# Scatter of expert results to per-pair DRAM rows in the mixture-of-experts stage

A Trainium2 kernel in raw Bass, reviewed for correctness before it was run.

## The reference

~~~python
import math
import jax
import jax.numpy as jnp
from jax import lax
import numpy as np
D_MODEL = 1024
BATCH = 1
SEQ = 512
DEPTH = 1
DEC_BATCH = 8
DEC_SEQ = 8
PAST_LEN = 2048
PAGE_SIZE = 128
SSM_WIDTH = D_MODEL // 2
SSM_GROUP = 16
SSM_GROUPS = SSM_WIDTH // SSM_GROUP
SSM_STATE = 64
DT_MIN = 0.001
DT_MAX = 0.1
SWA_HEADS = 8
SWA_KV_HEADS = 2
SWA_REP = SWA_HEADS // SWA_KV_HEADS
SWA_HEAD_DIM = 64
SWA_WIDTH = SWA_HEADS * SWA_HEAD_DIM
SWA_KV_WIDTH = SWA_KV_HEADS * SWA_HEAD_DIM
WINDOW = 128
REL_BUCKETS = 32
REL_MAX_DIST = 128
MEM_TOKENS = 256
MEM_HEADS = 4
MEM_HEAD_DIM = 128
MEM_WIDTH = MEM_HEADS * MEM_HEAD_DIM
N_BRANCHES = 3
IN_SPLITS = (SSM_WIDTH, SWA_WIDTH, SWA_KV_WIDTH, SWA_KV_WIDTH, MEM_WIDTH)
IN_COLS = sum(IN_SPLITS) + N_BRANCHES * D_MODEL
N_EXPERT_GROUPS = 4
EXPERTS_PER_GROUP = 8
N_EXPERTS = N_EXPERT_GROUPS * EXPERTS_PER_GROUP
TOP_K_IN_GROUP = 2
D_EXPERT = D_MODEL // 4
EPS = 1e-6
NEG_INF = -1e30
kernel_name = 'hybrid_s5_swa_sink_memx_hmoe_step'
def rmsnorm(x, g):
    xf = x.astype(jnp.float32)
    xf = xf * lax.rsqrt(jnp.mean(xf * xf, axis=-1, keepdims=True) + EPS)
    return xf.astype(x.dtype) * g
def _ssm_combine(e1, e2):
    a1r, a1i, b1r, b1i = e1
    a2r, a2i, b2r, b2i = e2
    return (a2r * a1r - a2i * a1i,
            a2r * a1i + a2i * a1r,
            a2r * b1r - a2i * b1i + b2r,
            a2r * b1i + a2i * b1r + b2i)
def s5_scan(u, h0_re, h0_im, lp):
    f32 = jnp.float32
    bsz, t = u.shape[:2]
    uf = u.astype(f32).reshape(bsz, t, SSM_GROUPS, SSM_GROUP)
    lr = lp['lam_re'].astype(f32)
    li = lp['lam_im'].astype(f32)
    dt = jnp.exp(lp['log_dt'].astype(f32))[:, None]
    mag = jnp.exp(lr * dt)
    a_re = mag * jnp.cos(li * dt)
    a_im = mag * jnp.sin(li * dt)
    den = lr * lr + li * li
    f_re = ((a_re - 1.0) * lr + a_im * li) / den
    f_im = (a_im * lr - (a_re - 1.0) * li) / den
    br = lp['bm_re'].astype(f32)
    bi = lp['bm_im'].astype(f32)
    bb_re = f_re[..., None] * br - f_im[..., None] * bi
    bb_im = f_re[..., None] * bi + f_im[..., None] * br
    bu_re = jnp.einsum('btgh,gph->btgp', uf, bb_re)
    bu_im = jnp.einsum('btgh,gph->btgp', uf, bb_im)
    aa_re = jnp.broadcast_to(a_re, bu_re.shape)
    aa_im = jnp.broadcast_to(a_im, bu_im.shape)
    cum_a_re, cum_a_im, cum_b_re, cum_b_im = lax.associative_scan(
        _ssm_combine, (aa_re, aa_im, bu_re, bu_im), axis=1)
    h0r = h0_re.astype(f32)[:, None]
    h0i = h0_im.astype(f32)[:, None]
    h_re = cum_a_re * h0r - cum_a_im * h0i + cum_b_re
    h_im = cum_a_re * h0i + cum_a_im * h0r + cum_b_im
    y = (jnp.einsum('btgp,ghp->btgh', h_re, lp['cm_re'].astype(f32))
         - jnp.einsum('btgp,ghp->btgh', h_im, lp['cm_im'].astype(f32))
         + lp['d_skip'].astype(f32).reshape(SSM_GROUPS, SSM_GROUP) * uf)
    return y.reshape(bsz, t, SSM_WIDTH).astype(u.dtype), h_re[:, -1], h_im[:, -1]
def t5_bucket(dist):
    n = jnp.maximum(dist, 0)
    max_exact = REL_BUCKETS // 2
    nf = jnp.maximum(n, 1).astype(jnp.float32)
    large = max_exact + (jnp.log(nf / max_exact) / math.log(REL_MAX_DIST / max_exact)
                         * (REL_BUCKETS - max_exact)).astype(jnp.int32)
    large = jnp.minimum(large, REL_BUCKETS - 1)
    return jnp.where(n < max_exact, n, large)
def sink_band_attention(q, k, v, kmask, sinks, rel_table):
    f32 = jnp.float32
    tq = q.shape[-3]
    tk = k.shape[-3]
    qg = q.reshape(q.shape[:-2] + (SWA_KV_HEADS, SWA_REP, SWA_HEAD_DIM))
    s = jnp.einsum('...qgrd,...kgd->...grqk', qg, k).astype(f32) * (SWA_HEAD_DIM ** -0.5)
    dist = jnp.arange(tq)[:, None] + WINDOW - jnp.arange(tk)[None, :]
    bias = rel_table[t5_bucket(dist)].astype(f32)
    bias = jnp.moveaxis(bias, -1, 0).reshape(SWA_KV_HEADS, SWA_REP, tq, tk)
    valid = (dist >= 0) & (dist < WINDOW) & kmask
    s = jnp.where(valid, s + bias, NEG_INF)
    sink = sinks.astype(f32).reshape(SWA_KV_HEADS, SWA_REP, 1, 1)
    m = jnp.maximum(jnp.max(s, axis=-1, keepdims=True), sink)
    e = jnp.exp(s - m)
    p = e / (jnp.sum(e, axis=-1, keepdims=True) + jnp.exp(sink - m))
    o = jnp.einsum('...grqk,...kgd->...qgrd', p.astype(v.dtype), v)
    return o.reshape(o.shape[:-3] + (SWA_WIDTH,))
def swa_prompt(q, k, v, sinks, rel_table):
    b, t = q.shape[:2]
    nblk = t // WINDOW
    qb = q.reshape(b, nblk, WINDOW, SWA_HEADS, SWA_HEAD_DIM)
    pad = jnp.zeros((b, WINDOW, SWA_KV_HEADS, SWA_HEAD_DIM), k.dtype)
    kb = jnp.concatenate([pad, k], axis=1).reshape(b, nblk + 1, WINDOW, SWA_KV_HEADS, SWA_HEAD_DIM)
    vb = jnp.concatenate([pad, v], axis=1).reshape(b, nblk + 1, WINDOW, SWA_KV_HEADS, SWA_HEAD_DIM)
    kk = jnp.concatenate([kb[:, :-1], kb[:, 1:]], axis=2)
    vv = jnp.concatenate([vb[:, :-1], vb[:, 1:]], axis=2)
    kpos = jnp.arange(nblk)[:, None] * WINDOW + jnp.arange(2 * WINDOW)[None, :] - WINDOW
    kmask = (kpos >= 0)[:, None, None, None, :]
    o = sink_band_attention(qb, kk, vv, kmask, sinks, rel_table)
    return o.reshape(b, t, SWA_WIDTH)
def mem_project(mem, lp):
    b, n = mem.shape[:2]
    kv = rmsnorm(mem, lp['mem_norm_g']) @ lp['w_mem_kv']
    k, v = jnp.split(kv, 2, axis=-1)
    return (k.reshape(b, n, MEM_HEADS, MEM_HEAD_DIM), v.reshape(b, n, MEM_HEADS, MEM_HEAD_DIM))
def mem_attention(q, k, v):
    s = jnp.einsum('bqhd,bkhd->bhqk', q, k).astype(jnp.float32) * (MEM_HEAD_DIM ** -0.5)
    p = jax.nn.softmax(s, axis=-1).astype(v.dtype)
    o = jnp.einsum('bhqk,bkhd->bqhd', p, v)
    return o.reshape(o.shape[:2] + (MEM_WIDTH,))
def hier_moe(x, lp):
    f32 = jnp.float32
    shp = x.shape
    xt = x.reshape(-1, D_MODEL)
    g_logits = (xt @ lp['w_rg']).astype(f32) + lp['b_rg'].astype(f32)
    g_prob = jax.nn.softmax(g_logits, axis=-1)
    g_w, g_idx = lax.top_k(g_prob, 1)
    e_logits = ((xt @ lp['w_rexp']).astype(f32) + lp['b_rexp'].astype(f32)).reshape(
        -1, N_EXPERT_GROUPS, EXPERTS_PER_GROUP)
    e_in = jnp.einsum('ng,nge->ne', jax.nn.one_hot(g_idx[:, 0], N_EXPERT_GROUPS, dtype=f32), e_logits)
    e_prob = jax.nn.softmax(e_in, axis=-1)
    e_w, e_idx = lax.top_k(e_prob, TOP_K_IN_GROUP)
    w = e_w / jnp.sum(e_w, axis=-1, keepdims=True) * g_w
    expert_id = g_idx * EXPERTS_PER_GROUP + e_idx
    combine = jnp.einsum('nk,nke->ne', w, jax.nn.one_hot(expert_id, N_EXPERTS, dtype=f32)).astype(x.dtype)
    y = jnp.zeros_like(xt)
    for e in range(N_EXPERTS):
        h = jax.nn.silu(xt @ lp['w_e_gate'][e]) * (xt @ lp['w_e_up'][e])
        y = y + combine[:, e:e + 1] * (h @ lp['w_e_down'][e])
    return y.reshape(shp)
def trunk_layer(x, h0_re, h0_im, swa_k_past, swa_v_past, mem_k, mem_v, lp, rel_table):
    b, t = x.shape[:2]
    xn = rmsnorm(x, lp['norm1_g'])
    split_at = [int(i) for i in np.cumsum(IN_SPLITS)]
    u, q, k, v, qm, gates = jnp.split(xn @ lp['w_in'], split_at, axis=-1)
    y_ssm, h_re, h_im = s5_scan(u, h0_re, h0_im, lp)
    z = jax.nn.gelu(y_ssm)
    z = z * jax.nn.sigmoid(z @ lp['w_glu'] + lp['b_glu'])
    q = q.reshape(b, t, SWA_HEADS, SWA_HEAD_DIM)
    k = k.reshape(b, t, SWA_KV_HEADS, SWA_HEAD_DIM)
    v = v.reshape(b, t, SWA_KV_HEADS, SWA_HEAD_DIM)
    if swa_k_past is None:
        o_swa = swa_prompt(q, k, v, lp['sinks'], rel_table)
        k_buf, v_buf = k[:, -WINDOW:], v[:, -WINDOW:]
    else:
        kk = jnp.concatenate([swa_k_past.astype(k.dtype), k], axis=1)
        vv = jnp.concatenate([swa_v_past.astype(v.dtype), v], axis=1)
        o_swa = sink_band_attention(q, kk, vv, True, lp['sinks'], rel_table)
        k_buf, v_buf = kk[:, -WINDOW:], vv[:, -WINDOW:]
    o_mem = mem_attention(qm.reshape(b, t, MEM_HEADS, MEM_HEAD_DIM), mem_k.astype(qm.dtype), mem_v.astype(qm.dtype))
    g = jax.nn.sigmoid(gates.reshape(b, t, N_BRANCHES, D_MODEL))
    merged = (g[:, :, 0] * (z @ lp['w_br_ssm'])
              + g[:, :, 1] * (o_swa @ lp['w_br_swa'])
              + g[:, :, 2] * (o_mem @ lp['w_br_mem']))
    x = x + merged @ lp['w_out']
    x = x + hier_moe(rmsnorm(x, lp['norm2_g']), lp)
    return x, h_re, h_im, k_buf, v_buf
def setup_inputs(seed: int = 0) -> dict:
    key = jax.random.key(seed)
    ks = jax.random.split(key, 38)
    f32 = jnp.float32
    def nrm(i, shape, scale=1.0):
        return jax.random.normal(ks[i], shape, f32) * scale
    n_idx = jnp.arange(SSM_STATE, dtype=f32)
    return {
        'x_prompt': nrm(0, (BATCH, SEQ, D_MODEL)),
        'x_sample': nrm(1, (DEC_BATCH, DEC_SEQ, D_MODEL)),
        'cache_swa_k': nrm(2, (DEPTH, DEC_BATCH, WINDOW, SWA_KV_HEADS, SWA_HEAD_DIM)),
        'cache_swa_v': nrm(3, (DEPTH, DEC_BATCH, WINDOW, SWA_KV_HEADS, SWA_HEAD_DIM)),
        'state_ssm_re': nrm(4, (DEPTH, DEC_BATCH, SSM_GROUPS, SSM_STATE), 0.3),
        'state_ssm_im': nrm(5, (DEPTH, DEC_BATCH, SSM_GROUPS, SSM_STATE), 0.3),
        'cache_mem_k': nrm(6, (DEPTH, DEC_BATCH, MEM_TOKENS, MEM_HEADS, MEM_HEAD_DIM)),
        'cache_mem_v': nrm(7, (DEPTH, DEC_BATCH, MEM_TOKENS, MEM_HEADS, MEM_HEAD_DIM)),
        'mem_prompt': nrm(8, (BATCH, MEM_TOKENS, D_MODEL)),
        'norm1_g': 1.0 + nrm(9, (DEPTH, D_MODEL), 0.01),
        'w_in': nrm(10, (DEPTH, D_MODEL, IN_COLS), D_MODEL ** -0.5),
        'lam_re': -0.5 + nrm(11, (DEPTH, SSM_GROUPS, SSM_STATE), 0.01),
        'lam_im': math.pi * n_idx + nrm(12, (DEPTH, SSM_GROUPS, SSM_STATE), 0.01),
        'log_dt': jax.random.uniform(ks[13], (DEPTH, SSM_GROUPS), f32, math.log(DT_MIN), math.log(DT_MAX)),
        'bm_re': nrm(14, (DEPTH, SSM_GROUPS, SSM_STATE, SSM_GROUP), (2 * SSM_GROUP) ** -0.5),
        'bm_im': nrm(15, (DEPTH, SSM_GROUPS, SSM_STATE, SSM_GROUP), (2 * SSM_GROUP) ** -0.5),
        'cm_re': nrm(16, (DEPTH, SSM_GROUPS, SSM_GROUP, SSM_STATE), (2 * SSM_STATE) ** -0.5),
        'cm_im': nrm(17, (DEPTH, SSM_GROUPS, SSM_GROUP, SSM_STATE), (2 * SSM_STATE) ** -0.5),
        'd_skip': nrm(18, (DEPTH, SSM_WIDTH)),
        'w_glu': nrm(19, (DEPTH, SSM_WIDTH, SSM_WIDTH), SSM_WIDTH ** -0.5),
        'b_glu': nrm(20, (DEPTH, SSM_WIDTH), 0.01),
        'sinks': nrm(21, (DEPTH, SWA_HEADS), 0.5),
        'rel_table': nrm(22, (REL_BUCKETS, SWA_HEADS), 0.1),
        'mem_norm_g': 1.0 + nrm(23, (DEPTH, D_MODEL), 0.01),
        'w_mem_kv': nrm(24, (DEPTH, D_MODEL, 2 * MEM_WIDTH), D_MODEL ** -0.5),
        'w_br_ssm': nrm(25, (DEPTH, SSM_WIDTH, D_MODEL), SSM_WIDTH ** -0.5),
        'w_br_swa': nrm(26, (DEPTH, SWA_WIDTH, D_MODEL), SWA_WIDTH ** -0.5),
        'w_br_mem': nrm(27, (DEPTH, MEM_WIDTH, D_MODEL), MEM_WIDTH ** -0.5),
        'w_out': nrm(28, (DEPTH, D_MODEL, D_MODEL), 0.5 * D_MODEL ** -0.5),
        'norm2_g': 1.0 + nrm(29, (DEPTH, D_MODEL), 0.01),
        'w_rg': nrm(30, (DEPTH, D_MODEL, N_EXPERT_GROUPS), D_MODEL ** -0.5),
        'b_rg': nrm(31, (DEPTH, N_EXPERT_GROUPS), 0.01),
        'w_rexp': nrm(32, (DEPTH, D_MODEL, N_EXPERTS), D_MODEL ** -0.5),
        'b_rexp': nrm(33, (DEPTH, N_EXPERTS), 0.01),
        'w_e_gate': nrm(34, (DEPTH, N_EXPERTS, D_MODEL, D_EXPERT), D_MODEL ** -0.5),
        'w_e_up': nrm(35, (DEPTH, N_EXPERTS, D_MODEL, D_EXPERT), D_MODEL ** -0.5),
        'w_e_down': nrm(36, (DEPTH, N_EXPERTS, D_EXPERT, D_MODEL), D_EXPERT ** -0.5),
        'final_norm_g': 1.0 + nrm(37, (D_MODEL,), 0.01),
    }
def reference(x_prompt, x_sample, cache_swa_k, cache_swa_v, state_ssm_re, state_ssm_im,
              cache_mem_k, cache_mem_v, mem_prompt,
              norm1_g, w_in, lam_re, lam_im, log_dt, bm_re, bm_im, cm_re, cm_im, d_skip,
              w_glu, b_glu, sinks, rel_table, mem_norm_g, w_mem_kv, w_br_ssm, w_br_swa, w_br_mem,
              w_out, norm2_g, w_rg, b_rg, w_rexp, b_rexp, w_e_gate, w_e_up, w_e_down, final_norm_g):
    layer_params = {
        'norm1_g': norm1_g, 'w_in': w_in, 'lam_re': lam_re, 'lam_im': lam_im, 'log_dt': log_dt,
        'bm_re': bm_re, 'bm_im': bm_im, 'cm_re': cm_re, 'cm_im': cm_im, 'd_skip': d_skip,
        'w_glu': w_glu, 'b_glu': b_glu, 'sinks': sinks, 'mem_norm_g': mem_norm_g, 'w_mem_kv': w_mem_kv,
        'w_br_ssm': w_br_ssm, 'w_br_swa': w_br_swa, 'w_br_mem': w_br_mem, 'w_out': w_out,
        'norm2_g': norm2_g, 'w_rg': w_rg, 'b_rg': b_rg, 'w_rexp': w_rexp, 'b_rexp': b_rexp,
        'w_e_gate': w_e_gate, 'w_e_up': w_e_up, 'w_e_down': w_e_down,
    }
    xp, xs = x_prompt, x_sample
    zero_state = jnp.zeros((x_prompt.shape[0], SSM_GROUPS, SSM_STATE), jnp.float32)
    pk, pv, pre, pim, pmk, pmv = [], [], [], [], [], []
    sk, sv, sre, sim = [], [], [], []
    for l in range(DEPTH):
        lp = {name: arr[l] for name, arr in layer_params.items()}
        mk, mv = mem_project(mem_prompt, lp)
        xp, hr, hi, kb, vb = trunk_layer(xp, zero_state, zero_state, None, None, mk, mv, lp, rel_table)
        xs, hrs, his, kbs, vbs = trunk_layer(xs, state_ssm_re[l], state_ssm_im[l], cache_swa_k[l], cache_swa_v[l],
                                             cache_mem_k[l], cache_mem_v[l], lp, rel_table)
        pk.append(kb); pv.append(vb)
        pre.append(hr.astype(x_prompt.dtype)); pim.append(hi.astype(x_prompt.dtype))
        pmk.append(mk); pmv.append(mv)
        sk.append(kbs.astype(cache_swa_k.dtype)); sv.append(vbs.astype(cache_swa_v.dtype))
        sre.append(hrs.astype(state_ssm_re.dtype)); sim.append(his.astype(state_ssm_im.dtype))
    y_prompt = rmsnorm(xp, final_norm_g)
    y_sample = rmsnorm(xs, final_norm_g)
    new_swa_k_prompt = jnp.stack(pk, axis=0)
    new_swa_v_prompt = jnp.stack(pv, axis=0)
    new_ssm_re_prompt = jnp.stack(pre, axis=0)
    new_ssm_im_prompt = jnp.stack(pim, axis=0)
    new_mem_k_prompt = jnp.stack(pmk, axis=0)
    new_mem_v_prompt = jnp.stack(pmv, axis=0)
    new_swa_k_sample = jnp.stack(sk, axis=0)
    new_swa_v_sample = jnp.stack(sv, axis=0)
    new_ssm_re_sample = jnp.stack(sre, axis=0)
    new_ssm_im_sample = jnp.stack(sim, axis=0)
    return (y_prompt, y_sample,
            new_swa_k_prompt, new_swa_v_prompt, new_ssm_re_prompt, new_ssm_im_prompt,
            new_mem_k_prompt, new_mem_v_prompt,
            new_swa_k_sample, new_swa_v_sample, new_ssm_re_sample, new_ssm_im_sample)
_drawn_inputs = setup_inputs
def setup_inputs(seed=0):
    import zlib
    import numpy as np
    out = dict(_drawn_inputs(seed))
    spreads = {}
    factors = {'norm1_g': 5.586,
     'lam_re': 18.287,
     'b_glu': 50.408,
     'sinks': 64.0,
     'rel_table': 3.174,
     'mem_norm_g': 5.826,
     'final_norm_g': 29.466,
     'cm_im': 2.885,
     'norm2_g': 8.0,
     'b_rg': 8.0,
     'b_rexp': 8.0}
    for name, (base, spread) in spreads.items():
        noise = np.random.default_rng([zlib.crc32(name.encode()), seed]).standard_normal(out[name].shape)
        drawn = base * np.exp(spread * noise) if base else spread * noise
        out[name] = jnp.asarray(drawn.astype(out[name].dtype))
    for name, factor in factors.items():
        out[name] = (out[name] * factor).astype(out[name].dtype)
    return out
~~~

## The kernel before

This version passed the check below.

Parts that the change does not touch are left out, as marked.

~~~python
from contextlib import ExitStack
import concourse.bass as bass
from concourse import mybir
F32 = mybir.dt.float32
U32 = mybir.dt.uint32
I32 = mybir.dt.int32
ALU = mybir.AluOpType
ACT = mybir.ActivationFunctionType
AX = mybir.AxisListType.X
P = 128
D = 1024
KT = D // P
NP_, NB, NQ = 512, 8, 8
T = NP_ + NB * NQ
TT = 5
ROWS = [128, 128, 128, 128, 64]
TH = T // 2
G, CH, ST = 32, 16, 64
L = 8
NC = T // L
PC = NP_ // L
MEM, MH = 256, 4
MEM_SCALE = float(128) ** -0.5
SWA_SCALE = 0.125
NE, DE = 32, 256
PAIRS = 2 * T
RB = 64
OVER = 20
BLK = NE + OVER
NPAIR, NPAIR_ALL = NE // 2, BLK // 2
NOROW = 4096
WB = 2048
NBLOCKS = 34
RING = 4
EPS = 1e-6
TWO_PI_A, TWO_PI_B, TWO_PI_C = 6.28125, 0.0019354820251464844, -1.7484555314695172e-07
MAGIC = 12582912.0
O_W = 0
O_X = 8192
O_TH = 12800
O_Z = 17408
O_O = 19712
O_H = O_Z
O_Q = 24320
O_UG = 26624
O_KT = 28928
O_KV = 29504
O_RS, O_EPS, O_KTS = 30784, 30800, 30816
O_ID = 31360
O_ONE = 31488
O_SM = 31616
O_PW = 32640
O_A = 34368
WORDS = 53136
REGIONS = [(0, O_TH), (O_TH, O_A), (O_A, WORDS)]
S_LR, S_LI, S_LD, S_G1, S_GM, S_BG, S_DS, S_SK, S_SS = 0, 32, 64, 96, 104, 112, 116, 148, 156
N_SMALL = 158
S_T = 160
S_A8 = 640
S_SC = 768
S_ST = 896
A_VT, A_Y, A_UC, A_TAIL = O_A, O_A + 4096, O_A + 8704, O_A + 12800
A_US = A_TAIL
A_KS = A_TAIL + 2560
A_S = A_TAIL
SLOTS = PC + NB + 1 + NB
A_ZERO = A_TAIL + 5184
A_UP = A_TAIL
A_XR = [O_A + 1024 * t for t in range(4)] + [O_A + 8704]
O_XG, O_DG = O_O, O_UG
A_MK, A_MV = O_A, O_A + 2048
A_MKV, A_KMT, A_SB, A_SKT = O_A + 4096, O_A + 6144, O_A + 7168, O_A + 7444
A_SC, A_PT, A_BI, A_SV, A_SVN = O_A + 8532, O_A + 10580, O_A + 12628, O_A + 14676, O_A + 15700
A_QZ, A_QS, A_SEL = O_A + 16724, O_A + 17748, O_A + 18004
A_THG = O_A + 8704
O_QM = O_O + 2304
A_WG = O_A
# ... lines 78 to 80 left out
M_R = O_TH + 2416
M_XG, M_XGT = 22528, 24576
M_THE, M_HID, M_HT, M_YO = 26624, 27136, 27648, 28160
M_IDX = 30208
M_JUNK = O_KT
M_GF = M_XG
A_GL = A_TAIL
SLOTS_E = [O_A + 2048 * j for j in range(9)] + [O_SM] + [O_W + 2048 * j for j in (2, 3, 0, 1)]
SLOTS_E += [O_X, O_X + 2048, O_TH]
NSLOT = len(SLOTS_E)
# ... lines 91 to 98 left out
CHUNKS = plan_chunks()
CHUNK_AT = {name: n for n, name in enumerate(CHUNKS)}
N_MAIN = 6 * NPAIR
N_CONST = 372
# ... lines 103 to 106 left out
R_TRI, R_IOTA, R_GRP, R_PF = _take(128), _take(64), _take(32), _take(20)
R_LG, R_GM, R_IX = _take(40 * TT), _take(8 * TT), _take(8 * TT)
R_GX, R_GE, R_EP, R_EM, R_ED = _take(TT), _take(4 * TT), _take(32), _take(8 * TT), _take(TT)
R_EK, R_MK, R_M, R_MC = _take(2 * TT), _take(64 * TT), _take(32 * TT), _take(32 * TT)
R_TM = O_PW + 1024
R_NB, R_RA, R_OB, R_FL, R_OV = _take(96), _take(10), _take(10), _take(10), _take(10)
R_W0, R_W1, R_SS = _take(TT), _take(TT), _take(16)
R_RH, R_EV, R_TB = _take(256), _take(256), _take(64)
R_BV, R_CNT = R_LG, R_TM
# ... lines 116 to 140 left out
EARLY = 4
PIECES = [f"c{d}" for d in range(8)] + [f"g{j}{h}" for j in range(EARLY, EARLY + 3) for h in "ab"]
# ... lines 143 to 145 left out
FILL = [1, 1, 1, 1, 1, 1, 1, 1, 1, 1, 2, 2, 4, 4, 4, 4]
# ... lines 147 to 152 left out
BRANCH_BLOCKS = list(dict.fromkeys(piece_block(q) for q in PIECES))
UNITS = [("w", qt, kv) for qt in range(2) for kv in range(2)] + [("ms", 0, 0)]
UNITS += [("w", qt, kv) for qt in range(2, 4) for kv in range(2)] + [("ws", 0, 0), ("ms", 1, 0)]
UNITS += [("m", qt, 0) for qt in range(4)]
SAMPLE = [n for n, unit in enumerate(UNITS) if unit[0] in ("ws", "ms")]
SWA = [n for n, unit in enumerate(UNITS) if unit[0] in ("w", "ws")]
J = plan_jobs()
def build(nc, small, ssm, h0, xT, x, memT, mem, wstream, wexp, bias, sbias, skT, sv, mkT, mv, cache_k, cache_v,
          const, rows, wr, out_y, out_kvp, out_mem, out_sk, out_sv, out_ssm):
    u_d = nc.dram_tensor("u_rows", [T, 512], F32)
    k_d = nc.dram_tensor("k_pad", [G, CH, 240], F32)
    kvs_d = nc.dram_tensor("kv_sample", [64, 256], F32)
    x2_d = nc.dram_tensor("xn2_rows", [T, D], F32)
    y_d = nc.dram_tensor("expert_rows", [PAIRS, D], F32)
    def regions(name, dtype):
        tensors = []
        with ExitStack() as stack:
            for i, (start, end) in enumerate(REGIONS):
                tensors.append(stack.enter_context(nc.sbuf_tensor(f"{name}{i}", [P, end - start], dtype)))
        return tensors
    sb = regions("sb", F32)
    with ExitStack() as ctx:
        def sem(name):
            return ctx.enter_context(nc.semaphore(name))
        ps = [ctx.enter_context(nc.psum_tensor(f"ps{i}", [P, 1024], F32)) for i in range(4)]
# ... lines 178 to 224 left out
        xg_ready = [sem(f"xg_ready{i}") for i in range(2)]
        y_sent = [sem(f"y_sent{i}") for i in range(2)]
        xt_ps, xT_sb, gu_ps, th_ready, hid_ready, hT_ps, hT_sb, y_ps, y_copied = (
            sem(n) for n in ("xt_ps", "xT_sb", "gu_ps", "th_ready", "hid_ready", "hT_ps", "hT_sb", "y_ps", "y_copied"))
# ... lines 229 to 258 left out
        def _(sp):
            sp.dma_start(at(O_SM, (1, N_SMALL)), small).then_inc(ld["small"], 16)
            for s in range(RING):
# ... lines 262 to 264 left out
                if s == 1:
                    for t in range(TT):
                        R = ROWS[t]
# ... lines 268 to 296 left out
            with sp.If(overflow(sp) > 0):
# ... lines 298 to 302 left out
                for s in range(2):
                    sp.wait_ge(y_sent[s], 16 * (NPAIR_ALL // 2))
            for s in range(2):
                sp.wait_ge(y_sent[s], 16 * (NPAIR // 2))
            sp.dma_start(at(M_GF, (1, D)), bass.AP(rows.tensor, rows.offset + D, [[0, P], [1, D]])).then_inc(ld["gf"], 16)
            for t in range(TT):
                R = ROWS[t]
# ... lines 310 to 312 left out
            for t in range(TT):
                R = ROWS[t]
# ... lines 315 to 318 left out
        def _(pe):
# ... lines 320 to 347 left out
            def rows_of(job, off, w, wn, n, src, t, kts=KT, wstep=None, srcw=T):
                wstep = wn if wstep is None else wstep
                R = ROWS[t]
# ... lines 351 to 380 left out
            for t in range(TT):
                R = ROWS[t]
# ... lines 383 to 644 left out
            def turn_norm(t):
                R = ROWS[t]
# ... lines 647 to 652 left out
            def logits(t):
                R = ROWS[t]
# ... lines 655 to 662 left out
            def ranks(t):
                R = ROWS[t]
# ... lines 665 to 671 left out
            def table(t):
                R = ROWS[t]
# ... lines 674 to 778 left out
            with pe.If(overflow(pe) > 0):
                pe.wait_ge(oh2_ready, 1)
                for x in range(2):
                    for n in range(10):
                        R = ROWS[n % TT]
# ... lines 784 to 788 left out
        def _(act):
# ... lines 790 to 801 left out
            for t in range(TT):
                R = ROWS[t]
# ... lines 804 to 824 left out
            for t in range(TT - 1):
                R = ROWS[t]
# ... lines 827 to 829 left out
            for t in range(TT - 1):
                R = ROWS[t]
# ... lines 832 to 986 left out
            def copy_x2T(t):
                R = ROWS[t]
# ... lines 989 to 996 left out
            for t in range(TT):
                R = ROWS[t]
# ... lines 999 to 1043 left out
            for t in range(TT):
                R = ROWS[t]
# ... lines 1046 to 1051 left out
        def _(dve):
# ... lines 1053 to 1086 left out
            for t in range(TT):
                R = ROWS[t]
# ... lines 1089 to 1233 left out
            CS = SLOTS * G
# ... lines 1235 to 1500 left out
                if t >= 2:
                    add_table(t - 2)
                add_h(2, t)
                if t >= 1:
                    choose(t - 1)
                add_h(3, t)
                norm(t)
            add_sides(0)
            place_rows(2)
            add_table(2)
            add_sides(2)
            choose(3)
            inverse_norm(4)
            choose(4)
            place_rows(3)
            place_rows(4)
            add_table(3)
            add_table(4)
            dve.sem_inc(idx_ready, 1)
            op(v.tensor_tensor(at(R_GE, (4, n5), (1, 4)), at(R_LG, (40, n5), (1, 4)), at(R_GM, (8, n5), (0, 4)), ALU.subtract), False)
            c.do(v.tensor_tensor(at(R_ED, (1, n5)), at(R_EM + 1, (8, n5)), at(R_EM, (8, n5)), ALU.subtract), gate_d)
            c.settle()
            cnt, nb, inc, ovo = R_CNT, R_NB, R_NB + 32, R_NB + 64
            filled(dve, "cnt")
            c.free(v.tensor_copy(at(cnt, (1, 32)), pat(pair("cnt"), 0, (1, 32))), "cnt")
            c.settle()
            def whole(dst, src, n, less):
                op(v.tensor_scalar(at(dst, (1, n)), at(src, (1, n)), 1.0 / RB, -(less + RB / 2 - 0.5) / RB, ALU.mult, ALU.add))
                op(v.tensor_scalar(at(dst, (1, n)), at(dst, (1, n)), MAGIC, None, ALU.add))
                op(v.tensor_scalar(at(dst, (1, n)), at(dst, (1, n)), MAGIC, None, ALU.subtract))
            whole(nb, cnt, 32, 1)
            op(v.tensor_scalar(at(nb, (1, 32)), at(nb, (1, 32)), 0.0, None, ALU.max))
            op(v.tensor_tensor_scan(at(inc, (1, 32)), at(O_ONE, (1, 32)), at(nb, (1, 32)), 0.0, ALU.mult, ALU.add))
            op(v.tensor_tensor(at(ovo, (1, 32)), at(inc, (1, 32)), at(nb, (1, 32)), ALU.subtract))
            op(v.tensor_tensor(at(R_TM, (32, OVER), (1, 32)), at(inc, (0, OVER), (1, 32)), at(R_IOTA, (1, OVER), (0, 32)), ALU.is_le))
            op(v.tensor_reduce(at(R_TM, (1, OVER)), at(R_TM, (32, OVER), (1, 32)), AX, ALU.add))
            op(v.tensor_scalar(at(R_TM, (1, OVER)), at(R_TM, (1, OVER)), float(NE - 1), None, ALU.min))
            op(v.tensor_copy(at(M_IDX + 256, (1, OVER)).bitcast(I32), at(R_TM, (1, OVER))), False)
            c.do(v.tensor_copy(at(M_IDX + 256 + OVER, (1, 1)).bitcast(I32), at(inc + 31, (1, 1))), idx_ready)
            dve.wait_ge(gate_e, 2)
            op(v.tensor_reduce(at(R_W0, (1, n5)), at(R_GE, (4, n5), (1, 4)), AX, ALU.add), False)
            op(v.tensor_scalar(at(R_W1, (1, n5)), at(R_ED, (1, n5)), 1.0, None, ALU.add))
            op(v.tensor_tensor(at(R_W0, (1, n5)), at(R_W0, (1, n5)), at(R_W1, (1, n5)), ALU.mult))
            op(v.reciprocal(at(R_W0, (1, n5)), at(R_W0, (1, n5))))
            op(v.tensor_scalar(at(R_W0, (1, n5)), at(R_W0, (1, n5)), 0.5, None, ALU.mult))
            op(v.tensor_tensor(at(R_W1, (1, n5)), at(R_W0, (1, n5)), at(R_ED, (1, n5)), ALU.mult))
            def hidden(i):
                dve.wait_ge(th_ready, i + 1)
                g, u = pat(1, (i % 2) * 512, (1, 256)), pat(1, (i % 2) * 512 + 256, (1, 256))
                th, hid = at(M_THE + (i % 2) * 256, (1, 256)), at(M_HID + (i % 2) * 256, (1, 256))
                v.scalar_tensor_tensor(th, th, 1.0, g, ALU.add, ALU.mult).then_inc(t_ready, 1)
                dve.wait_ge(t_ready, i + 1)
                wait_pos(dve, hT_ps, i - 1)
                v.tensor_tensor(hid, th, u, ALU.mult).then_inc(hid_ready, 1)
            def result(i):
                dve.wait_ge(y_ps, i + 1)
                wait_pos(dve, y_sent[i % 2], 16 * (i // 2))
                v.tensor_copy(at(M_YO + (i % 2) * 1024, (1, 1024)), pat(3, 0, (1, 1024))).then_inc(y_copied, 1)
            def pairs(i0, i1):
                for i in range(i0, i1):
                    hidden(i)
                    if i > i0:
                        result(i - 1)
                result(i1 - 1)
            pairs(0, NPAIR)
            main, c = c, Chain(dve, over_step)
            with dve.If(overflow(dve) > 0):
                ra, ob, fl, ov = (at(o, (1, 10)) for o in (R_RA, R_OB, R_FL, R_OV))
                op(v.tensor_tensor(at(R_TM, (32, 10), (1, 32)), at(R_MK, (32, 10), (1, 32)), at(ovo, (0, 10), (1, 32)), ALU.mult))
                op(v.tensor_reduce(ob, at(R_TM, (32, 10), (1, 32)), AX, ALU.add), False)
                whole(R_FL, R_RA, 10, 0)
                op(v.tensor_scalar(ov, fl, 1.0, None, ALU.is_ge), False)
                op(v.scalar_tensor_tensor(ob, fl, -1.0, ob, ALU.add, ALU.add), False)
                op(v.scalar_tensor_tensor(ra, fl, -float(RB), ra, ALU.mult, ALU.add))
                op(v.tensor_tensor(ov, ov, at(R_PF, (1, 10)), ALU.mult), False)
                bv = at(R_BV, (OVER, 10), (1, OVER))
                op(v.tensor_tensor(bv, at(R_IOTA, (0, 10), (1, OVER)), at(R_OB, (1, 10), (0, OVER)), ALU.is_equal))
                op(v.tensor_tensor(bv, bv, at(R_OV, (1, 10), (0, OVER)), ALU.mult))
                c.do(v.tensor_tensor(at(R_TM, (RB, 10), (1, RB)), at(R_IOTA, (0, 10), (1, RB)), at(R_RA, (1, 10), (0, RB)),
                                     ALU.is_equal), oh2_ready)
                dve.wait_ge(tb2_ps, 1)
                op(v.tensor_copy(at(R_TB, (1, OVER // 2)), pat(2, 512, (1, OVER // 2))))
                numbers(R_TB, NPAIR, OVER // 2)
                pairs(NPAIR, NPAIR_ALL)
            c = main
            def combine(t):
                R = ROWS[t]
                h = at(O_H + t * D, (1, D), pn=R)
                dve.wait_ge(ld_row[t], 48 if t < TT - 1 else 64)
                op(v.scalar_tensor_tensor(h, at(A_WG + t * 2048, (1, D), pn=R), at(R_W0 + t, (1, 1), pn=R), h, ALU.mult, ALU.add))
                c.do(v.scalar_tensor_tensor(h, at(A_WG + t * 2048 + D, (1, D), pn=R), at(R_W1 + t, (1, 1), pn=R), h,
                                            ALU.mult, ALU.add), y_sum)
            def finish(t):
                R = ROWS[t]
                h = at(O_H + t * D, (1, D), pn=R)
                ss = at(R_SS + 8 + t, (1, 1), pn=R)
                dve.wait_ge(rootf, t + 1)
                if t == 0:
                    dve.wait_ge(ld["gf"], 16)
                op(v.reciprocal(ss, ss))
                c.do(v.scalar_tensor_tensor(h, h, ss, at(M_GF, (1, D), pn=R), ALU.mult, ALU.mult), y_done)
            combine(0)
            for t in range(TT):
                if t + 1 < TT:
                    combine(t + 1)
                finish(t)
        @block.gpsimd
        def _(pool):
            stores = [0]
            def store(dst, src):
                pool.dma_start(dst, src).then_inc(out_st, 16)
                stores[0] += 1
            pool.wait_ge(zero_set, 1)
            pool.dma_start(k_d[:, :, 0:112].rearrange("(a g) h c -> (g h) a c", g=8),
                           at(A_ZERO, (0, 4), (1, 112))).then_inc(kz_out, 16)
            for t in range(TT):
                R = ROWS[t]
                pool.wait_ge(u_sb, t + 1)
                pool.dma_start(u_d[t * 128:t * 128 + R, :], at(A_US + t * 512, (1, 512), pn=R)).then_inc(u_out, 16)
            pool.wait_ge(u_out, 16 * TT)
            pool.dma_start(at(A_UC, (1, 4096), pn=NC), u_d[:, :].rearrange("(c j) f -> c (j f)", j=L)).then_inc(ld["uc"], 16)
            pool.wait_ge(kv_sb, TT)
            pool.dma_start(kvs_d[:, :], at(O_KV + 4 * 256, (1, 256), pn=64)).then_inc(kvs_out, 16)
            for i in range(8):
                pool.wait_ge(ks_sb, i + 1)
                pool.dma_start(k_d[4 * i:4 * i + 4, :, 112:240].rearrange("g h c -> h g c"),
                               at(A_KS + (i % 4) * 512, (128, 4), (1, 128), pn=CH)).then_inc(k_out[i % 4], 16)
            for n in range(4):
                pool.wait_ge(k_out[n], 32)
            pool.dma_start(at(A_S + 64 * G, (SLOTS * G, 2), (1, NB * G)), h0).then_inc(ld["h0"], 16)
            filled(pool, "B3")
            for s in range(L):
                pool.dma_start(at(A_VT, (128, G), (1, 128), p0=CH * s, pn=CH),
                               k_d[:, :, 112 - CH * s:240 - CH * s].rearrange("g h c -> h g c")).then_inc(ld["T"], 16)
            store(out_kvp, at(O_KV + 3 * 256, (1, 256)))
            pool.wait_ge(scanned, 1)
            store(out_ssm, at(A_S + 72 * G, (1, 9 * G)))
            filled(pool, "Y3")
            pool.dma_start(at(A_MK, (1, KT * MEM)), memT).then_inc(ld["memT"], 16)
            pool.dma_start(at(A_MV, (D, 2), (1, D)), mem.rearrange("(t p) d -> p t d", p=P)).then_inc(ld["mem"], 16)
            pool.wait_ge(kvs_out, 16)
            pool.dma_start(at(A_SKT, (136, NB), (1, 128)), skT[:, :, :]).then_inc(ld["samp"], 16)
            pool.dma_start(at(A_SB, (1, 276)), sbias).then_inc(ld["samp"], 16)
            pool.wait_ge(kT_sb, 1)
            pool.dma_start(at(A_SKT + 128, (136, NB), (1, NQ)), at(O_KT + 512, (NQ, NB), (1, NQ))).then_inc(ld["samp"], 16)
            pool.wait_ge(zc_ready, 4)
            filled(pool, "Z3")
            pool.dma_start(at(A_BI, (1, 2048)), bias).then_inc(ld["bias"], 16)
            pool.dma_start(at(A_SV, (1, 1024)), sv).then_inc(ld["svn"], 16)
            pool.wait_ge(ld["svn"], 16)
            pool.dma_start(at(A_SVN, (128, NB), (1, 128), pn=NQ),
                           kvs_d[:, 128:256].rearrange("(b q) f -> q b f", q=NQ)).then_inc(svn_ready, 16)
            store(out_sk[:, 0:120, :], cache_k[:, 8:128, :])
            store(out_sv[:, 0:120, :], cache_v[:, 8:128, :])
            store(out_sk[:, 120:128, :], kvs_d[:, 0:128].rearrange("(b q) f -> b q f", q=NQ))
            store(out_sv[:, 120:128, :], kvs_d[:, 128:256].rearrange("(b q) f -> b q f", q=NQ))
            pool.wait_ge(mkv_sb, 4)
            store(out_mem.rearrange("(t p) f -> p t f", p=128), at(A_MKV, (1024, 2), (1, 1024)))
            for a in range(2):
                for part, src in enumerate((mkT, mv)):
                    if part or a:
                        filled(pool, f"{'S' if part else 'O'}{UNITS.index(('ms', a if part else a - 1, 0))}")
                    for b4 in range(4):
                        pool.dma_start(at(A_MK + b4 * 1024, (1, 1024)), src[4 * a + b4]).then_inc(ld_kv[b4], 16)
            for t in range(TT):
                R = ROWS[t]
                filled(pool, ("c7", "c7", "p7", "p7", "p15")[t])
                pool.dma_start(at(O_H + t * D, (1, D), pn=R), x[t * 128:t * 128 + R, :]).then_inc(ld_x[t], 16)
            pool.wait_ge(gate_used, 16)
            pool.dma_start(at(M_G2, (1, D)), bass.AP(rows.tensor, rows.offset, [[0, P], [1, D]])).then_inc(ld["rows"], 16)
            pool.dma_start(at(M_WR, (1, 368)), wr).then_inc(ld["wr"], 16)
            pool.dma_start(at(R_TRI, (1, N_CONST - 128)), const[:, 128:N_CONST]).then_inc(ld["rows"], 16)
            for t in range(TT):
                R = ROWS[t]
                if t == TT - 1:
                    filled(pool, f"w2{t}")
                    nc.gpsimd.memset(at(M_XG, (1, 2048)), 0.0).then_inc(xg_clear, 1)
                if t == TT - 1:
                    pool.wait_ge(h_ready, 4 * TT)
                    pool.wait_ge(ld["rows"], 32)
                    pool.wait_ge(x2_out[0], 32)
                    nc.gpsimd.tensor_tensor(at(M_X2, (1, D), pn=R), at(O_H + t * D, (1, D), pn=R), at(M_G2, (1, D), pn=R),
                                            ALU.mult).then_inc(x2_gain, 1)
                pool.wait_ge(x2_ready, t + 1)
                pool.dma_start(x2_d[t * 128:t * 128 + R, :], at(M_X2 + (t % 2) * 1024, (1, D), pn=R)).then_inc(x2_out[t % 2], 16)
            pool.wait_ge(idx_ready, 1)
            pool.wait_ge(x2_out[0], 48)
            pool.wait_ge(x2_out[1], 32)
            pool.wait_ge(xg_clear, 1)
            def gather(i):
                wait_pos(pool, xt_ps, i - 1)
                pool.indirect_dma_start(
                    out=at(M_XG + (i % 2) * 1024, (1, D)), out_offset=None, in_=x2_d[:, :],
                    in_offset=bass.IndirectOffsetOnAxis(at(M_IDX + 128 + i, (1, 1)).bitcast(U32), 0),
                    bounds_check=T - 1, oob_is_err=False).then_inc(xg_ready[i % 2], 16)
            def scatter(i):
                pool.wait_ge(y_copied, i + 1)
                pool.indirect_dma_start(
                    out=y_d[:, :], out_offset=bass.IndirectOffsetOnAxis(at(M_IDX + i, (1, 1)).bitcast(U32), 0),
                    in_=at(M_YO + (i % 2) * 1024, (1, D)), in_offset=None,
                    bounds_check=PAIRS - 1, oob_is_err=False).then_inc(y_sent[i % 2], 16)
            def pairs(i0, i1):
                gather(i0)
                gather(i0 + 1)
                for i in range(i0, i1):
                    if i + 2 < i1:
                        gather(i + 2)
                    if i > i0:
                        scatter(i - 1)
                scatter(i1 - 1)
                for s in range(2):
                    pool.wait_ge(y_sent[s], 16 * (i1 // 2))
            pairs(0, NPAIR)
            with pool.If(overflow(pool) > 0):
                pool.wait_ge(idx_ready, 3)
                pairs(NPAIR, NPAIR_ALL)
            pool.wait_ge(out_st, 16 * stores[0])
def columns_block(w, cols):
    w = w[:, cols]
    return w.reshape(-1, P, w.shape[1]).transpose(1, 0, 2).reshape(P, -1)
def kernel(**inputs):
    import numpy as np
    import concourse.bacc as bacc
    from concourse.bass_utils import run_bass_kernel_spmd
    a = {k: np.asarray(v) for k, v in inputs.items()}
    f32 = np.float32
    cat, tile = np.concatenate, np.tile
    def dup(v):
        return cat([v.T, v.T])
    order = [4 * kv + 2 * pair_ + side for kv in range(2) for side in range(2) for pair_ in range(2)]
    small = cat([
        dup(a["lam_re"][0]), dup(a["lam_im"][0]), tile(a["log_dt"][0], (P, 1)),
        a["norm1_g"][0].reshape(KT, P).T, a["mem_norm_g"][0].reshape(KT, P).T, a["b_glu"][0].reshape(4, P).T,
        tile(a["d_skip"][0].reshape(G, CH).T, (8, 1)), tile(a["sinks"][0][order], (P, 1)),
        tile(np.repeat(a["sinks"][0].reshape(2, 4).T, NQ, axis=0), (4, 1))], axis=1)
    bm_re, bm_im = (a[n][0].transpose(1, 0, 2).reshape(ST, -1) for n in ("bm_re", "bm_im"))
    cm_re, cm_im = (a[n][0].transpose(2, 0, 1).reshape(ST, -1) for n in ("cm_re", "cm_im"))
    ssm = cat([cat([m, m]) for m in (bm_re, bm_im, cm_re, cm_im)], axis=1)
    s_re, s_im = (a[n][0].transpose(2, 0, 1).reshape(ST, -1) for n in ("state_ssm_re", "state_ssm_im"))
    h0 = np.stack([cat([s_re, s_im]), cat([s_im, s_re])], axis=1)
    x = cat([a["x_prompt"][0], a["x_sample"].reshape(-1, D)])
    xT = x.reshape(T, KT, P).transpose(2, 1, 0).reshape(P, -1)
    memT = a["mem_prompt"][0].reshape(MEM, KT, P).transpose(2, 1, 0).reshape(P, -1)
    w_in, w_kv = a["w_in"][0], a["w_mem_kv"][0]
    at = np.cumsum([0, 512, 512, 256, 512])
    ar = np.arange
    blocks = [columns_block(w_in, ar(256 * i, 256 * i + 256)) for i in range(2)]
    blocks += [columns_block(w_in, ar(at[2], at[3]))]
    blocks += [columns_block(w_in, ar(at[1] + 256 * i, at[1] + 256 * i + 256)) for i in range(2)]
    gates = at[4]
    blocks += [columns_block(w_in, ar(gates + 256 * i, gates + 256 * i + 256)) for i in range(4)]
    blocks += [columns_block(w_in, ar(at[3] + 256 * i, at[3] + 256 * i + 256)) for i in range(2)]
    gate_blocks = [columns_block(w_in, ar(gates + D + 256 * i, gates + D + 256 * i + 256)) for i in range(8)]
    blocks += gate_blocks[:EARLY // 2]
    blocks += [columns_block(w_kv, ar(256 * i, 256 * i + 256)) for i in range(4)]
    blocks += [columns_block(a["w_glu"][0], ar(512))]
    def products(w, i):
        return cat([columns_block(w, ar(128 * d, 128 * d + 128)) for d in range(4 * i, 4 * i + 4)], axis=1)
    branch = [a["w_br_swa"][0], a["w_br_mem"][0]]
    for kind, i in BRANCH_BLOCKS:
        blocks += [gate_blocks[i] if kind == "g" else products(a["w_br_ssm"][0], i) if kind == "c"
                   else products(branch[i // 2], i % 2)]
    blocks += [columns_block(a["w_out"][0], ar(256 * i, 256 * i + 256)) for i in range(4)]
    wstream = np.stack(blocks)
    gu = cat([a["w_e_gate"][0], a["w_e_up"][0]], axis=2).reshape(NE, KT, P, 2 * DE).transpose(0, 2, 1, 3).reshape(NE, P, -1)
    dn = a["w_e_down"][0].reshape(NE, 2, P, D).transpose(0, 2, 1, 3).reshape(NE, P, -1)
    wexp = cat([gu, dn], axis=2)
    n = ar(P)
    far = 16 + (np.log(np.maximum(n, 1).astype(f32) / f32(16)) / f32(np.log(8.0)) * f32(16)).astype(np.int32)
    bucket = np.where(n < 16, n, np.minimum(far, 31))
    table = cat([a["rel_table"], np.full((1, 8), -1e30, f32)])
    def biases(rows, keys):
        dist = rows[:, None] + P - keys[None, :]
        return table[np.where((dist >= 0) & (dist < P), bucket[np.clip(dist, 0, P - 1)], 32)]
    bias = biases(ar(P), ar(256)).transpose(0, 2, 1)[:, order].reshape(P, -1)
    sb_ = biases(ar(NQ), ar(136)).transpose(0, 2, 1).reshape(NQ, 2, 4, 136)
    own_head = np.repeat(np.eye(4, dtype=f32), NQ, axis=0)
    sbias = tile(cat([sb_.transpose(2, 0, 1, 3).reshape(32, -1), own_head], axis=1), (4, 1))
    ck, cv = (a[m][0].reshape(NB, P, P) for m in ("cache_swa_k", "cache_swa_v"))
    skT = ck.transpose(2, 0, 1)
    sv = cv.transpose(1, 0, 2).reshape(P, -1)
    mkT = a["cache_mem_k"][0].transpose(0, 3, 2, 1).reshape(NB, P, -1)
    mv = a["cache_mem_v"][0].reshape(NB, 2, P, 512).transpose(0, 2, 1, 3).reshape(NB, P, -1)
    pid = NOROW - cat([k * T + t * 128 + ar(P)[:, None] for T_ in (T, 0) for k in (0, T_ // T) for t in range(TT)], axis=1)
    const = cat([np.eye(P), np.triu(np.ones((P, P)), 1), tile(ar(64), (P, 1)), tile(ar(32) // 8, (P, 1)), pid], axis=1)
    rows = cat([a["norm2_g"][0], a["final_norm_g"]])[None]
    wr = cat([a["w_rg"][0], np.zeros((D, 4), f32), a["w_rexp"][0]], axis=1)
    wr_bias = cat([a["b_rg"][0], np.full(4, -3e38, f32), a["b_rexp"][0]])
    wr = cat([columns_block(wr, ar(40)), tile(wr_bias, (P, 1)), a["norm2_g"][0].reshape(KT, P).T], axis=1)
    ins = dict(small=small, ssm=ssm, h0=h0, xT=xT, x=x, memT=memT, mem=a["mem_prompt"][0], wstream=wstream, wexp=wexp, bias=bias, sbias=sbias,
               skT=skT, sv=sv, mkT=mkT, mv=mv, cache_k=ck, cache_v=cv, const=const.astype(f32), rows=rows, wr=wr)
    outs = dict(out_y=(T, D), out_kvp=(P, 256), out_mem=(MEM, 1024), out_sk=(NB, P, P), out_sv=(NB, P, P),
                out_ssm=(P, 9 * G))
    nc = bacc.Bacc("TRN2", target_bir_lowering=False, num_devices=1)
    arrays, args = {}, {}
    for k, v in ins.items():
        arrays["in_" + k] = np.ascontiguousarray(v)
        args[k] = nc.dram_tensor("in_" + k, v.shape, F32, kind="ExternalInput").ap()
    for k, shape in outs.items():
        args[k] = nc.dram_tensor(k, shape, F32, kind="ExternalOutput").ap()
    build(nc, **args)
    r = run_bass_kernel_spmd(nc, [arrays], core_ids=[0]).results[0]
    y, kvp, mem, ssm_o = r["out_y"], r["out_kvp"], r["out_mem"], r["out_ssm"].reshape(2, ST, 9, G)
    st = ssm_o.transpose(0, 2, 3, 1)
    return (y[:NP_].reshape(1, NP_, D), y[NP_:].reshape(NB, NQ, D),
            kvp[:, :P].reshape(1, 1, P, 2, 64), kvp[:, P:].reshape(1, 1, P, 2, 64),
            st[0, 0][None, None], st[1, 0][None, None],
            mem[:, :512].reshape(1, 1, MEM, MH, 128), mem[:, 512:].reshape(1, 1, MEM, MH, 128),
            r["out_sk"].reshape(1, NB, P, 2, 64), r["out_sv"].reshape(1, NB, P, 2, 64),
            st[0, 1:][None], st[1, 1:][None])
~~~

## The change

Each block pair's 128 expert output rows are sent from SBUF to the DRAM tensor `expert_rows` by an indirect DMA on the GpSimd queue, indexed by the routing table. The scatter now uses the DMA's add, so a result is accumulated into its destination row instead of replacing it. Padding slots still carry an index beyond `PAIRS - 1` and are dropped by the bounds check. The two rows of each token are later loaded and combined with the routing weights.

~~~diff
--- before.py
+++ after.py
@@ -1697,9 +1697,9 @@
                 pool.wait_ge(y_copied, i + 1)
                 pool.indirect_dma_start(
                     out=y_d[:, :], out_offset=bass.IndirectOffsetOnAxis(at(M_IDX + i, (1, 1)).bitcast(U32), 0),
                     in_=at(M_YO + (i % 2) * 1024, (1, D)), in_offset=None,
-                    bounds_check=PAIRS - 1, oob_is_err=False).then_inc(y_sent[i % 2], 16)
+                    compute_op=ALU.add, bounds_check=PAIRS - 1, oob_is_err=False).then_inc(y_sent[i % 2], 16)
             def pairs(i0, i1):
                 gather(i0)
                 gather(i0 + 1)
                 for i in range(i0, i1):
~~~

## The check

The check is the build for the chip, then a run in the instruction-level simulator with its race detector on. The run must end, and the outputs must be finite and agree with the reference within bounds. The ways it can end:

A. it passes
B. a data race: two accesses to the same memory (SBUF, PSUM or DRAM) that nothing orders, a PSUM bank conflict among them
C. a semaphore race: a wait that different increments can meet, or an increment or clear that is not ordered with a wait and can change what the wait sees
D. deadlock or hang: instructions wait on each other for ever, whether the build finds the cycle, the simulator stops, or the run times out
E. NaN or inf turns up in an output or on the way
F. wrong values: finite, but they differ from the reference by more than the check allows
G. a read of memory that was never written or still holds another tile's data, or an access out of bounds
H. the build refuses the kernel: no space, an operand or instruction that the hardware rules do not allow, or a check of the builder such as low-precision accumulation
I. the chip stops the program with an error

## The review, before the run

The change adds `compute_op=ALU.add` to the scatter into `y_d`. That turns a pure write of DRAM into a read, an add and a write, so the initial contents of `y_d` now matter.

**Initial contents of `y_d` (highest risk).**
- It is created by `y_d = nc.dram_tensor("expert_rows", [PAIRS, D], F32)`, with no input data behind it.
- The GpSimd program is shown in full and never fills it. It zeroes the pad of `k_d` from `A_ZERO` and clears `M_XG` with a memset, but does nothing of the kind for `y_d`.
- Parts of the SP program are left out. The earlier version needed no clear, because plain scatters overwrote each row before it was read. The diff adds no clear either.
- PAIRS = 2 × 576 = 1152 rows. Each row is named by one (choice, token) pair, so each receives exactly one add onto whatever was there.
- The simulator holds NaN in memory never written, and NaN + y is NaN. All 1152 rows should therefore end up NaN.

**How it reaches an output.**
- SP waits for `y_sent`, after which the expert rows appear at `A_WG + t * 2048` and at `+ D`.
- `combine(t)` does `h = A_WG * R_W0 + h`, then the same with `R_W1`. A NaN row poisons `h`, and `finish(t)` carries it to `out_y`.
- The simulator may stop earlier, at the DMA's own read or at the first Vector instruction that takes the rows.
- On a chip the result would depend on stale HBM.

**Ordering between scatters.**
- `result(i)` waits for `y_sent[i % 2]` to reach `16 * (i // 2)`. Scatter i therefore follows the completion of scatter i-2, but scatters i and i-1 can be in flight together.
- The Trainium skill's page "DMA: Bandwidth & Descriptors" warns that an accumulating DMA beside another access of the same bytes can lose data.
- Here the bytes are disjoint. Each pair has one expert block and one rank, and the overflow blocks take only ranks of 64 or more.
- The earlier plain scatters had the same overlap in flight and passed. A detector that took the whole tensor as the footprint would probably have objected then. Some risk remains, since the destination is now also read.

**Duplicate indices in one DMA.** Only padding slots share a value, NOROW = 4096. That is above `bounds_check=PAIRS - 1` = 1151, and `oob_is_err=False` drops them. Real rows are unique.

**Semaphore counts.** They are unchanged.
- The main pass has 16 scatters, 8 per slot, so 128 each. The pool waits for `16 * (i1 // 2)` = 128.
- With overflow there are 26 scatters, 13 per slot, so 208. SP waits for `16 * (NPAIR_ALL // 2)` = 208.
- No deadlock follows.

**Source buffer `M_YO`.** It has two halves of 1024 words, protected by the `y_sent` wait before each copy. Safe.

**Gather side.** `M_XG` is cleared, `xg_clear` is waited on, and the `x2_out` waits of 48 and 32 cover five stores. Untouched and safe.

**Legality.** The same skill page ties accumulate during DMA to the GpSimd path and describes scatters with accumulate-add. This DMA is on that queue, with fp32 on both sides and no cast. A refusal of `compute_op` together with the bounds check is possible but unlikely.

**Numerics.** Over a zeroed `y_d` the result would match the earlier one, since there is one addend per row. The change is harmless only if `y_d` starts at zero, and no visible line makes it so.

**Least trusted place.** The accumulating scatter onto the never-initialised `expert_rows`. The cause is a read of unwritten memory. Since `expert_rows`, a DRAM tensor of F32, reads as NaN while unwritten, the first visible symptom should be a NaN rather than a refused read.

Chances: A 6%, B 9%, C 1%, D 1%, E 59%, F 3%, G 15%, H 5%, I 1%.

Forecast: E.

## The result

The version produced NaN or inf.

~~~text
NonfiniteError: expert_rows has 131072 nan elements, 100%
~~~

## Why

**The fault.** The scatter gained `compute_op=ALU.add`. With that option the DMA no longer replaces a destination row. It reads the row, adds the result and writes the sum back. The destination is `y_d = nc.dram_tensor("expert_rows", [PAIRS, D], F32)`, which is scratch with no input behind it. The change adds no line that fills it. The GpSimd program, printed whole, writes it only through this scatter. The earlier version needed no fill, because each row was overwritten before it was loaded.

**How the message comes about.** The simulator fills unwritten memory with NaN. A scatter on top of that computes NaN + y, which is NaN, so even a row that has received its result still holds NaN. `PAIRS` is 2 × 576 = 1152 and `D` is 1024, so the whole tensor has 1,179,648 elements. The tool counted 131072, which is 128 × 1024, or one ninth of it. The message is therefore about one access of 128 rows, not about the tensor as a whole.

Two accesses have that size. One is a single scatter: two blocks of `RB = 64` slots, 1024 words each. The other, if each choice's rows come by a DMA of their own (those lines are left out), is a later load for one full token tile, whose destination `combine` uses as `A_WG + t * 2048`. The message names `expert_rows`, the DRAM tensor. The checker thus objected at a DMA on that tensor, before any Vector instruction used the rows in `combine`.

**The repair.** No repair is shown. The smallest one is to drop `compute_op=ALU.add` and keep the rest of the call. That gives back the earlier version, which passed this check. It is a cure: every real row index occurs once, so there is nothing to accumulate, and a plain write needs no earlier value.

Filling `y_d` with zeros before the first scatter, with a semaphore wait between the fill and the scatters, should also give right values: one addend per row onto zero. It would cost extra DRAM writes for no gain (not run). It would have to cover all 1152 rows.

The index tile, `bounds_check=PAIRS - 1`, `oob_is_err=False`, the `y_sent` counts and the two halves of `M_YO` have nothing to do with the fault. None of them differs from the version that passed.

**What the evidence does not settle.** It does not say whether the checker objected at a scatter or at the later load, since both fit 128 × 1024. It does not say how the simulator counts padding slots that the bounds check drops, although 100% was reported. The lines of the SP program that load the rows are left out. It also leaves open whether the race detector would accept overlapping accumulating scatters once the NaN is gone.

## On a chip

Harm is likely: the add would take in whatever the HBM behind `expert_rows` held, and `combine` would carry the wrong rows into `out_y`, with finite or non-finite values and no error to be expected. This rests on the code, which never fills the tensor, and on the skill's DMA page, which says an accumulating DMA reads its destination and writes it later. Nothing shown tells what that HBM holds at the start, and if it were all zero the first execution would come out right.

## The review in hindsight

The forecast was right. The deciding step was to see that the add turns a pure write into a read of the destination, and then to look for a writer of `y_d` before the scatter and find none: "The diff adds no clear either." That held although part of the SP program is left out, because the earlier version had no need of a clear.

The choice of E over G also came from a stated reason: `expert_rows`, a DRAM tensor of F32, reads as NaN while unwritten, so the first symptom would be a NaN and not a refused read. The message confirms it.

The place of the first report was left open among a DMA's own read, the first Vector instruction and the output. The message rules out the last two, because it names `expert_rows` and not an SBUF tensor or `out_y`. The later DMA load of the rows, which the message also fits, was mentioned as a path to the output but not listed as a place where the simulator could stop. This did not affect the letter.

## What to carry to other kernels

When a DMA changes from copy to accumulate, its destination becomes an input: find the line that gives every element the value its sum should start from before the first add, and the wait that orders it. Scratch that was safe under plain writes may have no such line, because nothing needed one. If each destination index occurs once over all the scatters and the old contents are not wanted, a plain write does the job and the add only brings in the old contents. The element count in a tool message, divided by the row length, can show whether it speaks of one access or of the whole tensor.
